# Bias-line construction collapsed to one eight-row matmul with a broadcast store, and the prompt score matmuls reordered by row half

A Trainium2 kernel in raw Bass, reviewed for correctness before it was run.

## The reference

~~~python
import math
import jax, jax.numpy as jnp
from jax import lax
import numpy as np
D_MODEL = 1024
BATCH = 1
SEQ = 512
DEPTH = 1
DEC_BATCH = 8
DEC_SEQ = 1
PAST_LEN = 2048
PAGE_SIZE = 128
HEAD_DIM = 64
N_HEADS = 8
N_KV_HEADS = 2
GROUP = N_HEADS // N_KV_HEADS
ATTN_WIDTH = N_HEADS * HEAD_DIM
KV_WIDTH = N_KV_HEADS * HEAD_DIM
POOL_WIDTH = D_MODEL - ATTN_WIDTH
POOL_WINDOWS = (2, 4, 8, 16)
POOL_GROUP = POOL_WIDTH // len(POOL_WINDOWS)
POOL_BUF = max(POOL_WINDOWS) - 1
IN_WIDTH = ATTN_WIDTH + 2 * KV_WIDTH + POOL_WIDTH
WINDOW = 128
ATTN_BLOCK = 128
N_BUCKETS = 32
MAX_EXACT = 16
REL_MAX_DIST = 128
N_EXPERTS = 32
TOP_K = 4
D_FF = D_MODEL
SWIGLU_LIMIT = 7.0
SWIGLU_ALPHA = 1.702
MOE_BLOCK = 128
EPS = 1e-6
NEG_INF = -1e30
kernel_name = "hybrid_swa_pool_moe_adaln_step"
def rms_norm(x, g):
    xf = x.astype(jnp.float32)
    y = xf * lax.rsqrt(jnp.mean(xf * xf, axis=-1, keepdims=True) + EPS)
    return (y * g.astype(jnp.float32)).astype(x.dtype)
def modulate(x, shift, scale):
    return x * (1 + scale[:, None, :]) + shift[:, None, :]
def modulation(c, w_ada, b_ada):
    return jnp.split(jax.nn.silu(c) @ w_ada + b_ada, 6, axis=-1)
def t5_bucket(rel):
    n = jnp.maximum(rel, 0)
    nf = jnp.maximum(n, 1).astype(jnp.float32)
    large = MAX_EXACT + (jnp.log(nf / MAX_EXACT) / math.log(REL_MAX_DIST / MAX_EXACT)
                         * (N_BUCKETS - MAX_EXACT)).astype(jnp.int32)
    large = jnp.minimum(large, N_BUCKETS - 1)
    return jnp.where(n < MAX_EXACT, n, large)
def attend(q, k, v, rel, valid, sinks, rel_table):
    s = jnp.einsum('...qkgd,...skd->...kgqs', q, k).astype(jnp.float32) * (HEAD_DIM ** -0.5)
    bias = rel_table[t5_bucket(rel)].astype(jnp.float32)
    bias = bias.reshape(rel.shape + (N_KV_HEADS, GROUP)).transpose(2, 3, 0, 1)
    s = jnp.where(valid[..., None, None, :, :], s + bias, NEG_INF)
    sink = jnp.broadcast_to(sinks.astype(jnp.float32).reshape(N_KV_HEADS, GROUP, 1, 1),
                            s.shape[:-1] + (1,))
    p = jax.nn.softmax(jnp.concatenate([s, sink], axis=-1), axis=-1)[..., :-1]
    return jnp.einsum('...kgqs,...skd->...qkgd', p.astype(v.dtype), v)
def swa_prompt(q, k, v, sinks, rel_table):
    B, S = q.shape[:2]
    nblk = S // ATTN_BLOCK
    qb = q.reshape(B, nblk, ATTN_BLOCK, N_KV_HEADS, GROUP, HEAD_DIM)
    kb = k.reshape(B, nblk, ATTN_BLOCK, N_KV_HEADS, HEAD_DIM)
    vb = v.reshape(B, nblk, ATTN_BLOCK, N_KV_HEADS, HEAD_DIM)
    def band(t):
        prev = jnp.concatenate([jnp.zeros_like(t[:, :1]), t[:, :-1]], axis=1)
        return jnp.concatenate([prev, t], axis=2)
    qi = jnp.arange(ATTN_BLOCK, dtype=jnp.int32)[:, None]
    si = jnp.arange(2 * ATTN_BLOCK, dtype=jnp.int32)[None, :]
    rel = qi + ATTN_BLOCK - si
    kpos = (jnp.arange(nblk, dtype=jnp.int32)[:, None] - 1) * ATTN_BLOCK + si
    valid = ((rel >= 0) & (rel < WINDOW))[None] & (kpos >= 0)[:, None, :]
    out = attend(qb, band(kb), band(vb), rel, valid, sinks, rel_table)
    return out.reshape(B, S, ATTN_WIDTH)
def swa_sample(q, k_new, v_new, cache_k, cache_v, sinks, rel_table):
    Bd, T = q.shape[:2]
    W = cache_k.shape[1]
    kk = jnp.concatenate([cache_k, k_new], axis=1)
    vv = jnp.concatenate([cache_v, v_new], axis=1)
    rel = jnp.arange(T, dtype=jnp.int32)[:, None] + W - jnp.arange(W + T, dtype=jnp.int32)[None, :]
    valid = (rel >= 0) & (rel < WINDOW)
    out = attend(q, kk, vv, rel, valid, sinks, rel_table)
    return out.reshape(Bd, T, ATTN_WIDTH), kk[:, -W:], vv[:, -W:]
def pool_mixer(ext, pos0, w_pool, pool_scale):
    B, L, C = ext.shape
    T = L - POOL_BUF
    e32 = ext.astype(jnp.float32)
    cs = jnp.concatenate([jnp.zeros((B, 1, C), jnp.float32), jnp.cumsum(e32, axis=1)], axis=1)
    hi = cs[:, POOL_BUF + 1:]
    u = e32[:, POOL_BUF:]
    pos = pos0 + jnp.arange(T, dtype=jnp.int32)
    outs = []
    for g, w in enumerate(POOL_WINDOWS):
        sl = slice(g * POOL_GROUP, (g + 1) * POOL_GROUP)
        lo = cs[:, POOL_BUF + 1 - w: POOL_BUF + 1 - w + T, sl]
        cnt = jnp.minimum(pos + 1, w).astype(jnp.float32)[None, :, None]
        d = (hi[..., sl] - lo) / cnt - u[..., sl]
        outs.append(d.astype(ext.dtype) @ w_pool[g])
    return jnp.concatenate(outs, axis=-1) * pool_scale
def moe_ffn(h, w_router, b_router, w1, b1, w2, b2):
    N, D = h.shape
    logits = (h @ w_router + b_router).astype(jnp.float32)
    topv, topi = lax.top_k(logits, TOP_K)
    gates = jax.nn.softmax(topv, axis=-1)
    NK = N * TOP_K
    flat_e = topi.reshape(NK)
    flat_g = gates.reshape(NK)
    flat_t = jnp.repeat(jnp.arange(N, dtype=jnp.int32), TOP_K)
    order = jnp.argsort(flat_e)
    se, st, sg = flat_e[order], flat_t[order], flat_g[order]
    counts = jnp.bincount(flat_e, length=N_EXPERTS)
    starts = jnp.cumsum(counts) - counts
    padded = (counts + MOE_BLOCK - 1) // MOE_BLOCK * MOE_BLOCK
    pad_end = jnp.cumsum(padded)
    pad_start = pad_end - padded
    dest = pad_start[se] + (jnp.arange(NK, dtype=jnp.int32) - starts[se])
    n_blocks = -(-NK // MOE_BLOCK) + N_EXPERTS
    P = n_blocks * MOE_BLOCK
    buf_t = jnp.zeros((P,), jnp.int32).at[dest].set(st)
    buf_g = jnp.zeros((P,), jnp.float32).at[dest].set(sg)
    block_e = jnp.minimum(jnp.searchsorted(pad_end, jnp.arange(n_blocks, dtype=jnp.int32) * MOE_BLOCK,
                                           side='right'), N_EXPERTS - 1)
    def run_block(args):
        tok, e = args
        xb = h[tok]
        gu = xb @ w1[e] + b1[e]
        gate, up = gu[:, :D_FF], gu[:, D_FF:]
        gate = jnp.minimum(gate, SWIGLU_LIMIT)
        up = jnp.clip(up, -SWIGLU_LIMIT, SWIGLU_LIMIT)
        act = (up + 1) * (gate * jax.nn.sigmoid(SWIGLU_ALPHA * gate))
        return act @ w2[e] + b2[e]
    out = lax.map(run_block, (buf_t.reshape(n_blocks, MOE_BLOCK), block_e)).reshape(P, D)
    out = out * buf_g[:, None].astype(out.dtype)
    return jnp.zeros_like(h).at[buf_t].add(out)
def mixer_inputs(x, shift, scale, norm_mix, w_in, q_norm, k_norm):
    B, T, _ = x.shape
    h = modulate(rms_norm(x, norm_mix), shift, scale)
    z = h @ w_in
    q, k, v, u = jnp.split(z, [ATTN_WIDTH, ATTN_WIDTH + KV_WIDTH, ATTN_WIDTH + 2 * KV_WIDTH], axis=-1)
    q = rms_norm(q.reshape(B, T, N_KV_HEADS, GROUP, HEAD_DIM), q_norm)
    k = rms_norm(k.reshape(B, T, N_KV_HEADS, HEAD_DIM), k_norm)
    v = v.reshape(B, T, N_KV_HEADS, HEAD_DIM)
    return q, k, v, u
def block_output(x, attn, pool, gate_mix, shift_ffn, scale_ffn, gate_ffn, w_out, norm_ffn,
                 w_router, b_router, w1, b1, w2, b2):
    x = x + gate_mix[:, None, :] * (jnp.concatenate([attn, pool], axis=-1) @ w_out)
    h = modulate(rms_norm(x, norm_ffn), shift_ffn, scale_ffn)
    B, T, D = h.shape
    y = moe_ffn(h.reshape(B * T, D), w_router, b_router, w1, b1, w2, b2).reshape(B, T, D)
    return x + gate_ffn[:, None, :] * y
def setup_inputs(seed: int = 0) -> dict:
    key = jax.random.key(seed)
    ks = jax.random.split(key, 26)
    def nrm(k, shape, scale):
        return jax.random.normal(k, shape, jnp.float32) * scale
    W_BUF = min(WINDOW, PAST_LEN)
    D = D_MODEL
    return {
        'x_prompt': nrm(ks[0], (BATCH, SEQ, D), 1.0),
        'x_sample': nrm(ks[1], (DEC_BATCH, DEC_SEQ, D), 1.0),
        'cache_k': nrm(ks[2], (DEPTH, DEC_BATCH, W_BUF, N_KV_HEADS, HEAD_DIM), 1.0),
        'cache_v': nrm(ks[3], (DEPTH, DEC_BATCH, W_BUF, N_KV_HEADS, HEAD_DIM), 1.0),
        'state_pool': nrm(ks[4], (DEPTH, DEC_BATCH, POOL_BUF, POOL_WIDTH), 1.0),
        'c_prompt': nrm(ks[5], (BATCH, D), 1.0),
        'c_sample': nrm(ks[6], (DEC_BATCH, D), 1.0),
        'rel_bias': nrm(ks[7], (N_BUCKETS, N_HEADS), 0.5),
        'norm_mix': 1.0 + nrm(ks[8], (DEPTH, D), 0.1),
        'w_ada': nrm(ks[9], (DEPTH, D, 6 * D), D ** -0.5),
        'b_ada': nrm(ks[10], (DEPTH, 6 * D), 0.02),
        'w_in': nrm(ks[11], (DEPTH, D, IN_WIDTH), D ** -0.5),
        'q_norm': 1.0 + nrm(ks[12], (DEPTH, HEAD_DIM), 0.1),
        'k_norm': 1.0 + nrm(ks[13], (DEPTH, HEAD_DIM), 0.1),
        'sinks': nrm(ks[14], (DEPTH, N_HEADS), 1.0),
        'w_pool': nrm(ks[15], (DEPTH, len(POOL_WINDOWS), POOL_GROUP, POOL_GROUP), POOL_GROUP ** -0.5),
        'pool_scale': 0.5 + nrm(ks[16], (DEPTH, POOL_WIDTH), 0.1),
        'w_out': nrm(ks[17], (DEPTH, D, D), D ** -0.5),
        'norm_ffn': 1.0 + nrm(ks[18], (DEPTH, D), 0.1),
        'w_router': nrm(ks[19], (DEPTH, D, N_EXPERTS), D ** -0.5),
        'b_router': nrm(ks[20], (DEPTH, N_EXPERTS), 0.01),
        'w1': nrm(ks[21], (DEPTH, N_EXPERTS, D, 2 * D_FF), D ** -0.5),
        'b1': nrm(ks[22], (DEPTH, N_EXPERTS, 2 * D_FF), 0.01),
        'w2': nrm(ks[23], (DEPTH, N_EXPERTS, D_FF, D), D_FF ** -0.5),
        'b2': nrm(ks[24], (DEPTH, N_EXPERTS, D), 0.01),
    }
def reference(x_prompt, x_sample, cache_k, cache_v, state_pool, c_prompt, c_sample, rel_bias,
              norm_mix, w_ada, b_ada, w_in, q_norm, k_norm, sinks, w_pool, pool_scale, w_out,
              norm_ffn, w_router, b_router, w1, b1, w2, b2):
    xp, xs = x_prompt, x_sample
    S = xp.shape[1]
    w_keep_p = min(WINDOW, S)
    nkp, nvp, npp, nks, nvs, nps = [], [], [], [], [], []
    for l in range(DEPTH):
        sh_m, sc_m, g_m, sh_f, sc_f, g_f = modulation(c_prompt, w_ada[l], b_ada[l])
        q, k, v, u = mixer_inputs(xp, sh_m, sc_m, norm_mix[l], w_in[l], q_norm[l], k_norm[l])
        attn = swa_prompt(q, k, v, sinks[l], rel_bias)
        ext = jnp.concatenate([jnp.zeros((u.shape[0], POOL_BUF, POOL_WIDTH), u.dtype), u], axis=1)
        pool = pool_mixer(ext, 0, w_pool[l], pool_scale[l])
        nkp.append(k[:, -w_keep_p:])
        nvp.append(v[:, -w_keep_p:])
        npp.append(ext[:, -POOL_BUF:])
        xp = block_output(xp, attn, pool, g_m, sh_f, sc_f, g_f, w_out[l], norm_ffn[l],
                          w_router[l], b_router[l], w1[l], b1[l], w2[l], b2[l])
        sh_m, sc_m, g_m, sh_f, sc_f, g_f = modulation(c_sample, w_ada[l], b_ada[l])
        q, k, v, u = mixer_inputs(xs, sh_m, sc_m, norm_mix[l], w_in[l], q_norm[l], k_norm[l])
        attn, k_win, v_win = swa_sample(q, k, v, cache_k[l], cache_v[l], sinks[l], rel_bias)
        ext = jnp.concatenate([state_pool[l], u], axis=1)
        pool = pool_mixer(ext, PAST_LEN, w_pool[l], pool_scale[l])
        nks.append(k_win)
        nvs.append(v_win)
        nps.append(ext[:, -POOL_BUF:])
        xs = block_output(xs, attn, pool, g_m, sh_f, sc_f, g_f, w_out[l], norm_ffn[l],
                          w_router[l], b_router[l], w1[l], b1[l], w2[l], b2[l])
    return (xp, xs, jnp.stack(nkp), jnp.stack(nvp), jnp.stack(npp),
            jnp.stack(nks), jnp.stack(nvs), jnp.stack(nps))
_drawn_inputs = setup_inputs
def setup_inputs(seed=0):
    import zlib
    import numpy as np
    out = dict(_drawn_inputs(seed))
    spreads = {}
    factors = {'b1': 8.0, 'b2': 8.0}
    for name, (base, spread) in spreads.items():
        noise = np.random.default_rng([zlib.crc32(name.encode()), seed]).standard_normal(out[name].shape)
        drawn = base * np.exp(spread * noise) if base else spread * noise
        out[name] = __import__('jax').numpy.asarray(drawn.astype(out[name].dtype))
    for name, factor in factors.items():
        out[name] = (out[name] * factor).astype(out[name].dtype)
    return out
~~~

## The kernel before

This version passed the check below.

Parts that the change does not touch are left out, as marked.

~~~python
from contextlib import ExitStack
import numpy as np
import concourse.bass as bass
from concourse import mybir
from concourse.alu_op_type import AluOpType as ALU
ACT = mybir.ActivationFunctionType
AX_X = mybir.AxisListType.X
F32, F32R, BF16, I32, U32 = (mybir.dt.float32, mybir.dt.float32r, mybir.dt.bfloat16, mybir.dt.int32,
                             mybir.dt.uint32)
P = 128
D = 1024
SEQ, NS = 512, 8
TOK = SEQ + NS
HD, NH, NKV, GROUP = 64, 8, 2, 4
AW, KVW, PW = 512, 128, 512
IN_W = AW + 2 * KVW + PW
WINDOWS = (2, 4, 8, 16)
BUF = 15
NE, TOPK, DFF = 32, 4, 1024
LIMIT, ALPHA, EPS, NEG = 7.0, 1.702, 1e-6, -1e30
TP = SEQ // P
TT = TP + 1
ROWS = [P] * TP + [NS]
TURN = [0, 1, 2, TP, 3]
KC = D // P
LINE = 3 * P - 1
UNITS, W1_UNITS = 12, 8
BIAS_BUFS = 3
RING = 13
ADA_SLOTS, ADA_MORE = 3, 3
ORDER = "CCBBCBDDADDBBCCDADCBDDADCBCBCBDD"
PINNED = 2
SPLIT = "AB"
CAP = {"A": 256, "B": 128, "C": 64, "D": 32}
ROWS_PER = {"A": 1, "B": 1, "C": 2, "D": 4}
HALVES = {"A": 4, "B": 2, "C": 1, "D": 1}
RANKED = list(range(PINNED)) + sorted(range(PINNED, NE), key=lambda p: "ABCD".index(ORDER[p]))
RANK_CAP = [CAP[ORDER[p]] for p in RANKED]
EXTRAS = 24
FAR = 4096
C_KEY, C_RANK, C_NO, C_SLOT = 0, NE, 2 * NE, 3 * NE
N_ROWS = 3 * NE + 256
# ... lines 43 to 48 left out
HB = counted([HALVES[c] for c in ORDER])
SB = counted([HALVES[c] if c in SPLIT else 0 for c in ORDER])
BB = counted([2 if c == "A" else 1 for c in ORDER])
GATHERED = [16 * sum(2 if c == "A" else 1 for c in ORDER[p % 2:p + 1:2]) for p in range(NE)]
# ... lines 53 to 60 left out
USED = {unit: n + 1 for n, unit in enumerate(pe_order())}
EARLY = [(1, u) for u in range(1, 5)]
LOADS = [(0, u) for u in range(UNITS)] + [unit for unit in pe_order() if unit[0] and unit not in EARLY]
FREED = [unit for unit in pe_order() if unit not in EARLY]
SLOT = {unit: n for n, unit in enumerate(LOADS[:RING])}
for after, unit in zip(FREED, LOADS[RING:]):
    SLOT[unit] = SLOT[after]
ALL_USED = NE * UNITS
SPLIT_UNITS = [unit for unit in pe_order() if ORDER[unit[0]] in SPLIT]
NTH = {unit: n for n, unit in enumerate(SPLIT_UNITS)}
HI = 4
def unit_dmas(p, u):
    return 2 if u < W1_UNITS and ORDER[p] == "A" else 1
def arrivals():
    total, at = [0] * RING, {}
# ... lines 76 to 79 left out
ARRIVED, SLOT_TOTAL = arrivals()
# ... lines 81 to 86 left out
def build(nc, i, o):
    m = Record()
    m.i, m.o = i, o
    with ExitStack() as ctx:
        def sem(name):
            return ctx.enter_context(nc.semaphore(name))
        m.sem = sem
        def dram(name, shape, dt):
            return nc.dram_tensor(name, shape, dt).ap()
# ... lines 96 to 104 left out
        m.bank = [ctx.enter_context(nc.psum_tensor(f"bank{b}", [P, 512], F32)) for b in range(8)]
# ... lines 106 to 135 left out
        m.dTs = small("dTs", [P, 4, NS])
        kept_end = kept[0]
        over = [over0]
        def ot(name, shape, dt=F32):
            t = at(name, shape, dt, over[0])
            over[0] += (int(np.prod(shape[1:])) * size[dt] + 31) // 32 * 32
            assert over[0] <= kept_end
            return t
        raw0 = (kept_end + 63) // 64 * 64
        SLOT_B = 2048 * 4
        m.raw = at("raw", [P, RING, 2048], F32, raw0)
        wproj0 = raw0 + 7 * SLOT_B
        m.w_in = at("w_in_sb", [P, KC, IN_W], F32, wproj0)
        m.w_out = at("w_out_sb", [P, KC, D], F32, wproj0)
        m.Kc = at("Kc", [P, NS, P], F32, raw0 + 6 * SLOT_B)
        m.relrep = at("relrep", [NE + 1, NH, P], F32, raw0 + 6 * SLOT_B)
        m.Vc = at("Vc", [P, NS, P], F32, raw0 + 6 * SLOT_B + 4096)
        H0 = raw0 + UNITS * SLOT_B
        s3 = raw0 + 3 * SLOT_B
        m.w_pool = at("w_pool_sb", [P, 4, P], F32, s3)
        m.sp = at("sp", [NS * BUF, PW], F32, s3 + 2048)
        m.spT = at("spT", [P, 4, NS, BUF], F32, s3 + 4096)
        m.oh_line = at("oh_line_sb", [NE + 1, 3 * P], F32, s3 + 6144)
        m.vrow = at("vrow", [12, P], F32, s3 + 7680)
        m.line = at("line", [P, NH, LINE], F32, raw0 + 4 * SLOT_B)
        m.late_rows = at("late_rows", [9, 4 * D], F32, raw0 + 4 * SLOT_B)
        m.crow = at("crow", [9, D], F32, raw0 + 4 * SLOT_B + 12288)
        m.ada_more = [at(f"ada_more{n}", [P, 2048], F32, H0 + place) for n, place in enumerate((81216, 89600, 41216))]
        m.bada_01 = at("bada_01", [9, 2 * D], F32, H0 + 68928)
        m.xs = at("xs", [P, TT, D], F32, H0)
        m.hT = at("hT", [P, KC, TOK], F32, H0 + 20480)
        m.mixT = at("mixT", [P, KC, TOK], F32, H0 + 20480)
        m.zero = at("zero", [P, D], F32, H0 + 37120)
        m.qT = at("qT", [P, 4, TOK], F32, H0 + 37120)
        m.kT = at("kT", [P, NKV, TOK], F32, H0 + 45440)
        m.vt = at("vt", [P, TT, KVW], F32, H0 + 49600)
        m.U = at("U", [P, 4, BUF + SEQ], F32, H0 + 52160)
        m.Us = at("Us", [P, 4, NS], F32, H0 + 60608)
        m.xn = at("xn", [P, 2, D], F32, H0 + 60736)
        m.bias = at("bias", [P, NH, 2 * P], F32, H0 + 60736)
# ... lines 176 to 179 left out
        m.Pb = (at("Pb_even", [P, NH, 2 * P], F32, H0 + 68928),
                at("Pb_odd", [P, NH, 2 * P], F32, raw0 + (UNITS - 1) * SLOT_B))
        m.zs = at("zs", [NS, 768], F32, H0 + 68928)
        m.KcT = at("KcT", [P, NS, P], F32, H0 + 78144)
# ... lines 184 to 205 left out
        m.oh_s = at("oh_s_sb", [NE + 1, P + 1], F32, H0 + 105984)
        m.relb = at("relb", [NE + 1, NH], F32, H0 + 106528)
        m.rel64 = at("rel64", [NE + 1, NS, NH], F32, H0 + 106560)
        m.kn = at("kn", [P, 2, KVW], F32, H0 + 105984)
# ... lines 210 to 230 left out
        assert r_at[0] <= H0 + 60736, r_at[0] - H0
        e_at = [raw0 + RING * SLOT_B]
        def et(name, shape, dt=F32):
            t = at(name, shape, dt, e_at[0])
            e_at[0] += (int(np.prod(shape[1:])) * size[dt] + 31) // 32 * 32
            return t
        m.rawr = [at(f"rawr{n}", [P, 2048], F32R, raw0 + n * SLOT_B) for n in range(RING)]
        m.hi = et("hi", [P, HI, 1024], F32R)
        m.xg = (et("xg_even", [P, 2, D]), et("xg_odd", [P, 1, D]))
# ... lines 240 to 301 left out
def head(nc, m):
    i, o, bank, sem = m.i, m.o, m.bank, m.sem
    sems = []
    def signal(name):
        sems.append(nc.alloc_semaphore(name=name))
# ... lines 307 to 438 left out
    ADA = 24
    CHUNKS = ADA // 2
    WHOLE = 8
    BB_ALL = 10 * 16
# ... lines 443 to 450 left out
    ada_bank = [bank[2 + c % 2] if c < 4 else bank[2 + 5 * (c % 2)] for c in range(CHUNKS)]
    def tok(t):
        return slice(t * P, t * P + ROWS[t])
    def load_unit(sp, e, p, u):
# ... lines 455 to 473 left out
    with nc.Block() as block:
        @block.sync
        def _(sp):
# ... lines 477 to 489 left out
            def store_mod(k):
                sp.wait_ge(s.mr_ready, 2 * k + 6)
                sp.dma_start(m.modd[k], m.late_rows[:, k * D:(k + 1) * D]).then_inc(s.mod_out, 16)
            for t in range(TT):
# ... lines 494 to 502 left out
            for n in range(WHOLE, ADA):
                load_ada(n)
                if n == WHOLE + 2:
                    sp.wait_ge(s.skew_out, 16)
                    sp.dma_start(m.late_rows[:], i["b_ada"][0:1, 2 * D:6 * D].to_broadcast([9, 4 * D])
                                 ).then_inc(s.bada_in, 16)
                if n in (12, 14, 16, 18):
# ... lines 510 to 513 left out
                    sp.dma_start(m.w_out[:, k:k + 2, :],
                                 i["w_out"][0, k * P:(k + 2) * P, :].rearrange("(k p) n -> p k n", p=P)
                                 ).then_inc(s.wout_in, 16)
                if n >= 15 and n % 4 == 3:
                    store_mod(n // 4 - 3)
            sp.wait_ge(s.bb_out, BB_ALL)
# ... lines 520 to 541 left out
            def store_rows(t):
                n = TURN.index(t)
                sp.wait_ge(s.h2_ready, n + 1)
                sp.dma_start(m.h2d[tok(t), :], m.h2[0:ROWS[t], n % 2, :]).then_inc(h2_free[n % 2], 16)
                sp.dma_start(y_rows(o, t), m.xs[0:ROWS[t], t, :]).then_inc(m.x1_out, 16)
            for t in TURN[:3]:
# ... lines 548 to 561 left out
        def _(gp):
# ... lines 563 to 566 left out
            gp.wait_ge(s.ident_ready, 1)
            gp.memset(m.relb[NE:NE + 1, :], 1.0).then_inc(s.pad_ready, 1)
            for dst, src in ((m.relb[0:NE, :], i["rel_bias"]),
                             (m.rel64[0:NE], i["rel_bias"].unsqueeze(1).to_broadcast([NE, NS, NH])),
                             (m.rel64[NE:NE + 1], i["sinks"].unsqueeze(1).to_broadcast([1, NS, NH])),
                             (m.oh_line[:], i["oh_line"]), (m.oh_s[:], i["oh_s"]),
                             (m.qn_bc[:], i["q_norm"].to_broadcast([P, HD])),
                             (m.kn_bc[:], i["k_norm"].to_broadcast([P, HD]))):
# ... lines 575 to 585 left out
            for n in range(4):
                gp.wait_ge(win_in[n], 16)
            gp.wait_ge(s.mr_ready, WHOLE // 2)
            gp.dma_start(m.bb[:, 0:2 * D], i["b1"][0]).then_inc(s.bb_in, 16)
            gp.dma_start(m.bb[:, 2 * D:3 * D], i["b2"][0]).then_inc(s.bb_in, 16)
            for dst, src in ((m.sinks_bc[:], i["sinks"].to_broadcast([P, NH])),
                             (m.br_bc[:], i["b_router"].to_broadcast([P, NE])),
                             (m.rec[:].rearrange("p g c -> p (g c)"),
                              i["rec"].rearrange("g c -> (g c)").unsqueeze(0).to_broadcast([P, 4 * (BUF + 1)])),
                             (m.w_pool[:], i["w_pool"][0].rearrange("g k n -> k g n")),
                             (m.sp[:], i["state_pool"][0].rearrange("b t c -> (b t) c"))):
                gp.dma_start(dst, src).then_inc(s.small_in, 16)
            for t in range(TT):
                gp.dma_start(m.yd[tok(t), :], m.zero[0:ROWS[t], :]).then_inc(s.zero_out, 16)
            gp.dma_start(sk[:, 0:P - 1], ck[:, 1:P]).then_inc(s.new_out, 16)
            gp.dma_start(sv[:, 0:P - 1], cv[:, 1:P]).then_inc(s.new_out, 16)
            gp.dma_start(su[:, 0:BUF - 1], i["state_pool"][0, :, 1:BUF]).then_inc(s.new_out, 16)
            gp.wait_ge(s.line_ready, NH)
            gp.dma_start(m.skew.rearrange("h (p n) -> p h n", n=LINE), m.line[:]).then_inc(s.skew_out, 16)
            gp.dma_start(m.Kc[:], ck.rearrange("b j g d -> j b (g d)")).then_inc(s.kv_in, 16)
            gp.dma_start(m.Vc[:], cv.rearrange("b j g d -> j b (g d)")).then_inc(s.kv_in, 16)
            gp.wait_ge(s.skew_out, 16)
            gp.wait_ge(s.x_tr, 2 * TT)
            for h in range(NH):
                src = m.skew[h, P - 1:P - 1 + P * (LINE - 1)].rearrange("(p n) -> p n", n=LINE - 1)
                gp.dma_start(m.bias[:, h, :], src[:, 0:2 * P]).then_inc(s.bias_in, 16)
            gp.wait_ge(s.bb_lo_done, 1)
            rows = m.bd.rearrange("e (s l) c -> e s l c", l=2)
            gp.dma_start(rows[:, :, 0, :], m.bb_hi[:].rearrange("e (s c) -> e s c", c=512)).then_inc(s.bb_out, 16)
            gp.dma_start(rows[:, :, 1, :], m.bb_lo[:].rearrange("e (s c) -> e s c", c=512)).then_inc(s.bb_out, 16)
            for l, part in enumerate((m.bb_hi, m.bb_lo)):
                up, down = part[:, 0:2 * D], part[:, 2 * D:3 * D].rearrange("e (q c) -> e q c", c=256)
                of = m.bd_32.rearrange("e (a q l) c -> e a l q c", a=2, l=2)[:, :, l]
                for sec in range(2):
                    cols = slice(256 * sec, 256 * sec + 256)
                    gp.dma_start(of[:, 0, :, cols], up[:, D * sec:D * sec + D].rearrange("e (q c) -> e q c", c=256)
                                 ).then_inc(s.bb_out, 16)
# ... lines 623 to 639 left out
            for g, w in enumerate(WINDOWS):
                gp.wait_ge(s.U_ready, g + 1)
                src = m.U[:, g, :]
                step, k = 1, 0
# ... lines 644 to 675 left out
            gp.iota(m.iota_e[:], pattern=[[1, NE]], base=0, channel_multiplier=0,
                    allow_small_or_imprecise_dtypes=True).then_inc(s.r_init, 1)
            gp.wait_ge(s.r_init, 4)
            gp.iota(m.tok_no[:], pattern=[[0, TT]], base=0, channel_multiplier=1,
                    allow_small_or_imprecise_dtypes=True).then_inc(s.r_init, 1)
            gp.wait_ge(s.r_init, 5)
            gp.memset(m.mask[:], 0.0).then_inc(s.r_init, 1)
# ... lines 683 to 685 left out
            gp.wait_ge(s.zeros_ready, 3)
            gp.tensor_copy(m.found[:, :, :, 0], m.tok_no[:].unsqueeze(1).to_broadcast([P, NE, TT])
                           ).then_inc(s.r_init, 1)
            gp.dma_start(m.sel[:], i["sel"]).then_inc(s.rows_in, 16)
# ... lines 690 to 692 left out
            gp.wait_ge(s.mod_out, 4 * 16)
            gp.wait_ge(s.sc_used, 4 * TP)
            gp.wait_ge(s.pm_ready, 4)
            for v, dst in ((0, m.gm_s), (2, m.g2_s), (1, m.s2_s)):
# ... lines 697 to 703 left out
            for n, t in enumerate(TURN[:3]):
                R = ROWS[t]
# ... lines 706 to 720 left out
        def _(act):
# ... lines 722 to 726 left out
            def norm_x(t):
                R = ROWS[t]
# ... lines 729 to 742 left out
            def take_x(t):
                act.wait_ge(s.x_tr, 2 * t + 1)
                R = ROWS[t]
# ... lines 746 to 752 left out
            act.wait_ge(s.ada_used, WHOLE)
            act.wait_ge(s.mr_ready, WHOLE // 2)
            act.wait_ge(s.bb_in, 32)
            nc.scalar.copy(m.bb_hi[:], m.bb[:]).then_inc(s.bb_hi_done, 1)
# ... lines 757 to 762 left out
            def take_sample_rows():
                act.wait_ge(s.bb_out, BB_ALL)
                for g, c0, c1, dst in ((0, 0, 320, m.zs[:, 0:320]), (1, 0, 320, m.zs[:, 320:640]),
                                       (2, 0, 128, m.zs[:, 640:768])):
                    nc.scalar.copy(dst, bank[3][32 * g:32 * g + NS, c0:c1]).then_inc(s.zs_ready, 1)
                nc.scalar.copy(m.uslast[:, 0:192], bank[3][64:64 + NS, 128:320]).then_inc(s.us_rows, 1)
                nc.scalar.copy(m.uslast[:, 192:512], bank[3][96:96 + NS, 0:320]).then_inc(s.us_rows, 1)
# ... lines 770 to 789 left out
            for g in range(4):
                act.wait_ge(s.u_ready, g + 1)
                if not g:
                    act.wait_ge(s.pad_ready, 3)
                nc.scalar.copy(m.U[:, g, BUF:], bank[4 + g][:]).then_inc(s.U_ready, 1)
            def exps(t, heads):
                if not heads[0]:
# ... lines 797 to 823 left out
            for t in range(TP):
# ... lines 825 to 834 left out
                nc.scalar.activation(m.mixT[:, 4 + t, 0:SEQ], bank[4][:], ACT.Copy,
                                     scale=m.vecsT[:, 8 + t:9 + t]).then_inc(s.pm_done, 1)
            take_attn(TP - 1)
            act.wait_ge(s.pms_ready, 1)
# ... lines 839 to 860 left out
            def store_rows(t):
                n = TURN.index(t)
                act.wait_ge(s.h2_ready, n + 1)
                act.dma_start(m.h2d[tok(t), :], m.h2[0:ROWS[t], n % 2, :]).then_inc(h2_free[n % 2], 16)
                act.dma_start(y_rows(o, t), m.xs[0:ROWS[t], t, :]).then_inc(m.x1_last, 16)
            def gate_exps(t):
                R = ROWS[t]
# ... lines 868 to 904 left out
        def _(v):
# ... lines 906 to 915 left out
            def mod_row(c):
# ... lines 917 to 926 left out
                if c in (8, 9):
                    step(added)
                    v.wait_ge(s.nf_in, 16)
                    added = v.scalar_tensor_tensor(row, row, 1.0, m.nf[:, c % 2 * 512:c % 2 * 512 + 512], ALU.add,
                                                   ALU.mult)
                added.then_inc(s.mr_ready, 1)
            for t in range(TT):
                R = ROWS[t]
                v.wait_ge(s.rms_ready, t + 1)
                v.reciprocal(m.rstd[0:R, t:t + 1], m.rstd[0:R, t:t + 1]).then_inc(s.rstd_ready, 1)
                if t:
                    v.wait_ge(s.x_tr, 2 * t)
                    v.tensor_copy(m.hT[:, 4:8, tok(t - 1)],
                                  bank[1][:].rearrange("p (k n) -> p k n", k=4)).then_inc(s.xT_dve, 1)
                if t in (2, TP):
                    mod_row(t // 2 - 1)
            v.wait_ge(s.x_tr, 2 * TT)
            v.tensor_copy(m.hT[:, 4:8, tok(TP)],
                          bank[1][:].rearrange("p (k n) -> p k n", k=4)[:, :, 0:NS]).then_inc(s.xT_dve, 1)
            v.wait_ge(s.small_in, 7 * 16)
            v.wait_ge(s.pad_ready, 2)
            v.tensor_copy(m.relrep[:], m.relb[:].unsqueeze(2).to_broadcast([NE + 1, NH, P])).then_inc(s.rel_ready, 1)
            mod_row(2)
            mod_row(3)
            v.wait_ge(s.mt_tr, 4)
            v.tensor_copy(m.modT[:].rearrange("p c n -> p (c n)"), bank[7][:, 0:144]).then_inc(s.modT_ready, 1)
            v.wait_ge(s.modT_ready, 1)
            v.wait_ge(s.vecs_ready, 1)
            step(v.scalar_tensor_tensor(m.g1T[:], m.modT[:, 8:16, :], 1.0,
                                        m.vecsT[:, 0:8].unsqueeze(2).to_broadcast([P, 8, 9]), ALU.add, ALU.mult))
            v.wait_ge(s.xT_act, TT)
            v.wait_ge(s.xT_dve, TT)
            for k in range(KC):
                v.tensor_scalar(m.hT[:, k, 0:SEQ], m.hT[:, k, 0:SEQ], m.g1T[:, k, 8:9], m.modT[:, k, 8:9],
                                ALU.mult, ALU.add).then_inc(s.h_ready, 1)
                if k % 2:
                    for h in (k - 1, k):
                        v.wait_ge(s.line_tr, h + 1)
                        v.tensor_copy(m.line[:, h, :], bank[6 + h % 2][:, 0:LINE]).then_inc(s.line_ready, 1)
            step(v.tensor_tensor(m.hT[:, :, SEQ:TOK], m.hT[:, :, SEQ:TOK], m.g1T[:, :, 0:NS], ALU.mult))
            v.tensor_tensor(m.hT[:, :, SEQ:TOK], m.hT[:, :, SEQ:TOK], m.modT[:, 0:8, 0:NS],
                            ALU.add).then_inc(s.h_ready, 1)
            v.wait_ge(s.bias64_tr, 1)
            v.tensor_copy(m.bias64[:], bank[6][0:64, 0:P + 1]).then_inc(s.bias64_ready, 1)
            v.wait_ge(s.bb_hi_done, 1)
            v.tensor_tensor(m.bb_lo[:], m.bb[:], m.bb_hi[:].bitcast(F32), ALU.subtract).then_inc(s.bb_lo_done, 1)
            def take_kT(t):
                v.wait_ge(s.qk_tr, t + 1)
                v.tensor_copy(m.kT[:, :, tok(t)], bank[1][:, 0:2 * P].rearrange("p (k n) -> p k n", k=2)
                              [:, :, 0:ROWS[t]]).then_inc(s.kT_ready, 1)
            for t in range(TT):
                R, zq, zk = ROWS[t], bank[4 + 2 * (t % 2)], bank[5 + 2 * (t % 2)]
                if t == TP:
                    zq, zk = m.zs[:, 0:512], m.zs[:, 512:768]
# ... lines 981 to 990 left out
                v.tensor_tensor(m.qn[0:R, :].rearrange("p (h d) -> p h d", d=HD),
                                zq[0:R, :].rearrange("p (h d) -> p h d", d=HD),
                                m.hrs[0:R, 0:NH].unsqueeze(2).to_broadcast([R, NH, HD]), ALU.mult)
                keys = m.kn[0:R, t // TP, :].rearrange("p (g d) -> p g d", d=HD)
                v.tensor_tensor(keys, zk[0:R, 0:KVW].rearrange("p (g d) -> p g d", d=HD),
                                m.hrs[0:R, NH:].unsqueeze(2).to_broadcast([R, NKV, HD]), ALU.mult).then_inc(s.kn_raw, 1)
                v.wait_ge(s.kn_raw, 2 * t + 1)
                v.tensor_tensor(m.qn[0:R, :].rearrange("p (h d) -> p h d", d=HD),
                                m.qn[0:R, :].rearrange("p (h d) -> p h d", d=HD),
                                m.qn_bc[0:R, :].unsqueeze(1).to_broadcast([R, NH, HD]), ALU.mult)
                v.tensor_tensor(keys, keys, m.kn_bc[0:R, :].unsqueeze(1).to_broadcast([R, NKV, HD]),
                                ALU.mult).then_inc(s.kn_raw, 1)
                v.wait_ge(s.kn_raw, 2 * t + 2)
# ... lines 1004 to 1021 left out
            def scores(t):
                c0 = 0 if t else P
                if not t:
                    v.wait_ge(s.bias_in, NH * 16)
                for j in range(4):
                    v.wait_ge(s.sc_ready, 4 * t + j + 1)
                    g, odd = j // 2, j % 2
                    heads = slice(4 * g + odd, 4 * g + odd + 3, 2)
                    if t >= 2:
                        v.wait_ge(s.pt_tr, 4 * (t - 2) + 2 * g + 2)
                    v.scalar_tensor_tensor(m.Pb[t % 2][:, heads, c0:],
                                           bank[4 + j][:].rearrange("p (a n) -> p a n", a=2)[:, :, c0:],
                                           HD ** -0.5, m.bias[:, heads, c0:], ALU.mult,
                                           ALU.add).then_inc(s.sc_used, 1)
            def maxima(t):
                c0 = 0 if t else P
                v.wait_ge(s.sc_used, 4 * t + 4)
                step(v.tensor_reduce(m.m8[:], m.Pb[t % 2][:, :, c0:], AX_X, ALU.max))
                step(v.tensor_tensor(m.m8[:], m.m8[:], m.sinks_bc[:], ALU.max))
                v.tensor_scalar(m.negm[:], m.m8[:], -1.0, None, ALU.mult)
# ... lines 1042 to 1048 left out
            def normed(t):
# ... lines 1050 to 1056 left out
                v.tensor_tensor(m.attn[:].rearrange("p (h d) -> p h d", d=HD),
                                bank[3][:].rearrange("p (h d) -> p h d", d=HD),
                                m.rden[:].unsqueeze(2).to_broadcast([P, NH, HD]), ALU.mult).then_inc(s.attn_ready, 1)
            v.wait_ge(s.bb_out, BB_ALL)
            v.wait_ge(s.small_in, 12 * 16)
# ... lines 1062 to 1078 left out
            for g in range(NKV):
                for q in range(GROUP):
                    src = 64 * (q % 2)
                    v.tensor_copy(m.qsT[64 * g:64 * g + 64, g, :, q],
                                  m.qT[src:src + 64, 2 * g + q // 2, SEQ:TOK]).then_inc(s.qs_ready, 1)
            v.wait_ge(s.ur_tr, 1)
            v.tensor_copy(m.ulast[:], bank[0][0:BUF, :]).then_inc(s.ur_ready, 1)
# ... lines 1086 to 1128 left out
            def gate_sum(t):
                R = ROWS[t]
                v.wait_ge(s.gate_exp, TURN.index(t) + 1)
                v.reciprocal(m.gsum[0:R, t:t + 1], m.gsum[0:R, t:t + 1]).then_inc(s.recip_ready, 1)
            def mixed(t):
# ... lines 1134 to 1136 left out
                if t in (0, TP):
                    v.wait_ge(s.bc_in if not t else s.bcs_in, 3 * 16)
                if n >= 2:
                    v.wait_ge(s.h2_tr, 2 * (n - 1))
# ... lines 1141 to 1182 left out
        def _(pe):
# ... lines 1184 to 1192 left out
            def ada(n):
                c, half = n // 2, n % 2
                pe.wait_ge(ada_in[ada_place(n)], ada_landed(n))
                if not half and c >= 2:
                    pe.wait_ge(s.mr_ready, c - 1)
                if not half and c >= 4 and c % 2:
                    pe.wait_ge(s.sc_used, 4 * min((c - 1) // 2, TP))
                for k in range(4):
                    last = mm(ada_bank[c][32 * k:32 * k + 9, :], m.cT[:, 4 * half + k, :],
                              ada_unit(n)[:, k * 512:(k + 1) * 512], start=half == 0, stop=half == 1)
                last.then_inc(s.ada_used, 1)
            def turn_x(t):
                R = ROWS[t]
# ... lines 1206 to 1214 left out
            def turn_mod(c):
                pe.wait_ge(s.mr_ready, c + 1)
                for b in range(4):
                    last = tr(bank[7][:, (4 * c + b) * 9:(4 * c + b + 1) * 9], m.mrow[:, c % 2, b * P:(b + 1) * P],
                              m.ident[0:9, 0:9])
                last.then_inc(s.mt_tr, 1)
            for t in range(TT):
                ada(t)
                if t == TP:
                    pe.wait_ge(s.vecs_ready, 1)
                    turn_mod(0)
                turn_x(t)
            ada(TT)
            turn_mod(1)
            ada(6)
            turn_mod(2)
            ada(7)
            turn_mod(3)
            def bias_line(h):
                if h >= 2:
                    pe.wait_ge(s.line_ready, h - 1)
                mm(bank[6 + h % 2][:, 0:LINE], m.relrep[:, h, :], m.oh_line[:, 0:LINE], start=True,
                   stop=True).then_inc(s.line_tr, 1)
            def turn_qk(t):
                R = ROWS[t]
                pe.wait_ge(s.qk_ready, t + 1)
                if t:
                    pe.wait_ge(s.qT_ready, t)
                    pe.wait_ge(s.kT_ready, t)
                else:
                    pe.wait_ge(s.xT_act, TT)
                    pe.wait_ge(s.xT_dve, TT)
                for c in range(4):
                    tr(bank[0][:, c * P:c * P + R], m.qn[0:R, c * P:(c + 1) * P], m.ident[0:R, 0:R])
                for g in range(NKV):
                    last = tr(bank[1][:, g * P:g * P + R], m.kd[0:R, g, :, :].rearrange("p a d -> p (a d)"),
                              m.ident[0:R, 0:R])
                last.then_inc(s.qk_tr, 1)
            pe.wait_ge(s.rel_ready, 1)
            pe.wait_ge(s.modT_ready, 1)
            for t in range(TT):
                R, b = ROWS[t], 4 + 2 * (t % 2)
                if t == 1:
                    pe.wait_ge(s.line_ready, NH)
                    mm(bank[6][0:64, 0:P + 1], m.rel64[:].rearrange("p b h -> p (b h)"), m.oh_s[:], start=True,
                       stop=True).then_inc(s.bias64_tr, 1)
                    pe.wait_ge(s.bias64_ready, 1)
                if t == TP:
                    pe.wait_ge(s.h_ready, KC + 1)
                if t == TP:
                    pe.wait_ge(s.mr_ready, 4)
                    for k in range(KC):
                        for g in range(4):
                            last = mm(bank[3][32 * g:32 * g + R, 0:320], m.hT[:, k, tok(t)],
                                      m.w_in[:, k, 320 * g:320 * g + 320], start=(k == 0), stop=(k == KC - 1))
                    last.then_inc(s.z_ready, 1)
                    turn_qk(t - 1)
                    continue
                if t >= 2:
                    pe.wait_ge(s.qk_ready, t - 1)
                    pe.wait_ge(s.vt_ready, t - 1)
                for k in range(KC):
                    if not t:
                        if not k % 2:
                            bias_line(k)
                            bias_line(k + 1)
                        pe.wait_ge(win_in[k // 2], 16)
                        pe.wait_ge(s.h_ready, k + 1)
                    mm(bank[b][0:R, :], m.hT[:, k, tok(t)], m.w_in[:, k, 0:512], start=(k == 0), stop=(k == KC - 1))
                    last = mm(bank[b + 1][0:R, 0:256], m.hT[:, k, tok(t)], m.w_in[:, k, 512:768], start=(k == 0),
                              stop=(k == KC - 1))
                last.then_inc(s.z_ready, 1)
                if t:
                    turn_qk(t - 1)
            for g in range(4):
                if not g % 2:
                    pe.wait_ge(s.vt_ready, 3 + g // 2)
                    pe.wait_ge(s.qk_ready, 3 + g // 2)
                for k in range(KC):
                    last = mm(bank[4 + g][:], m.w_in[:, k, 768 + g * P:768 + (g + 1) * P], m.hT[:, k, 0:SEQ],
                              start=(k == 0), stop=(k == KC - 1))
                last.then_inc(s.u_ready, 1)
            turn_qk(TP)
            pe.wait_ge(s.us_rows, 2)
            for g in range(4):
                last = tr(bank[3][:, g * NS:(g + 1) * NS], m.uslast[:, g * P:(g + 1) * P], m.ident[0:NS, 0:NS])
            last.then_inc(s.us_tr, 1)
            pe.wait_ge(s.qT_ready, TT)
            pe.wait_ge(s.small_in, 12 * 16)
            for g in range(4):
                last = tr(bank[0][:, g * 120:(g + 1) * 120], m.sp[:, g * P:(g + 1) * P], m.ident[0:120, 0:120])
            last.then_inc(s.sp_tr, 1)
            def score(t, banks=range(4)):
                c0 = 0 if t else P
                pe.wait_ge(s.qT_ready, t + 1)
                pe.wait_ge(s.kT_ready, t + 1)
                for j in banks:
                    if t:
                        pe.wait_ge(s.sc_used, 4 * (t - 1) + j + 1)
                    else:
                        pe.wait_ge(s.U_ready, j + 1)
                    if not j and t >= 2:
                        pe.wait_ge(s.pm_done, t - 1)
                    if j == 3 and t >= 2:
                        pe.wait_ge(s.mr_ready, 2 * t + 2)
                    g, odd = j // 2, j % 2
                    half = slice(64 * odd, 64 * odd + 64)
                    for a in range(2):
                        last = mm(bank[4 + j][:, a * 256 + c0:a * 256 + 256], m.qT[half, 2 * g + a, tok(t)],
                                  m.kT[half, g, t * P - P + c0:t * P + P], start=True, stop=True)
                    last.then_inc(s.sc_ready, 1)
            def turn_P(t, j):
                pe.wait_ge(s.p_ready, 4 * t + j + 1)
                if 4 * t + j >= 2:
                    pe.wait_ge(s.pt_ev, 4 * t + j - 1)
                else:
                    pe.wait_ge(s.spT_ready, 1)
                    pe.wait_ge(s.kT_ready, TT)
                for a in range(2):
                    for kb in range(0 if t else 1, 2):
                        last = tr(bank[j % 2][:, (2 * a + kb) * P:(2 * a + kb + 1) * P],
                                  m.Pb[t % 2][:, 2 * j + a, kb * P:(kb + 1) * P], m.ident[:])
                last.then_inc(s.pt_tr, 1)
            def values(t, j):
                pe.wait_ge(s.pt_ev, 4 * t + j + 1)
                if not j:
                    if t:
                        pe.wait_ge(s.at_ev, t)
# ... lines 1343 to 1358 left out
            for t in range(TP):
                if t + 1 < TP:
                    score(t + 1, range(3 if t else 4))
                ada(4 * t + 8)
                if not t:
                    ada(4 * t + 9)
                turn_P(t, 0)
# ... lines 1366 to 1377 left out
                pe.wait_ge(s.pooled, t + 1)
                pe.wait_ge(s.sc_used, 4 * min(t + 2, TP))
                if t:
                    pe.wait_ge(s.pm_done, t)
                mm(bank[4][:], m.w_pool[:, t, :], m.dT[:], start=True, stop=True).then_inc(s.pm_ready, 1)
                values(t, 2)
                ada(4 * t + 11)
                values(t, 3)
            turn_attn(TP - 1)
            pe.wait_ge(s.newkv_in, 32)
            pe.wait_ge(s.sc_used, 4 * TP)
            pe.wait_ge(s.pt_ev, 4 * TP)
            for half in range(2):
# ... lines 1391 to 1396 left out
            pe.wait_ge(s.wout_in, 64)
            pe.wait_ge(s.pm_done, 4)
            pe.wait_ge(s.at_ev, TP)
            def sample_scores():
                pe.wait_ge(s.dTs_ready, 4)
                pe.wait_ge(s.mr_ready, CHUNKS)
                for g in range(4):
                    last = mm(bank[2][:, g * NS:(g + 1) * NS], m.w_pool[:, g, :], m.dTs[:, g, :], start=True, stop=True)
                last.then_inc(s.pms_ready, 1)
                pe.wait_ge(s.kcT_ready, 2)
                pe.wait_ge(s.qs_ready, NH)
                pe.wait_ge(s.ur_ready, 1)
                for b in range(NS):
                    for g in range(NKV):
                        c = (b * NKV + g) * GROUP
                        last = mm(bank[1 - g][:, c:c + GROUP], m.KcT[64 * g:64 * g + 64, b, :], m.qsT[64 * g:64 * g + 64, g, b, :],
                                  start=True, stop=True)
                last.then_inc(s.s_sc, 1)
            def sample_values():
# ... lines 1416 to 1509 left out
def experts(nc, m):
# ... lines 1511 to 1530 left out
    h2d_of = {n: m.h2d.rearrange("t (h c) -> (t h) c", h=n) if n > 1 else m.h2d for n in (1, 2, 4)}
    def tok(t):
        return slice(t * P, t * P + ROWS[t])
    def by_64(rows):
# ... lines 1535 to 1574 left out
    with nc.Block() as block:
        @block.sync
        def _(sp):
# ... lines 1578 to 1609 left out
            for t in range(TP):
                sp.dma_start(m.yf[:, t, :], m.yd[tok(t), :]).then_inc(y_in[t], 16)
            sp.dma_start(m.yfs[:], by_64(m.yd[tok(TP), :])).then_inc(y_in[TP], 16)
            for t in range(TP):
                if t == 1:
# ... lines 1615 to 1825 left out
        def _(v):
# ... lines 1827 to 1833 left out
            def one_hot(p):
# ... lines 1835 to 1843 left out
                if parts == 1:
                    v.tensor_tensor(m.oh[:, :, 0:n], at.unsqueeze(2).to_broadcast([P, TT, n]),
                                    slot.unsqueeze(1).to_broadcast([P, TT, n]), ALU.is_equal).then_inc(oh_ready, 1)
                else:
                    shape = [P, TT, parts, n]
# ... lines 1849 to 1974 left out
            v.wait_ge(i_done, 2)
            v.tensor_reduce(m.slot_gate[:, 0, 0:1], bank[6][:, 8:11].unsqueeze(1), AX_X, ALU.add).then_inc(gates_ready, 1)
            one_hot(1)
            indices(1)
# ... lines 1979 to 2045 left out
        def _(pe):
# ... lines 2047 to 2128 left out
            def down_unit(c, u, slot):
# ... lines 2130 to 2145 left out
                last.then_inc(unit_used, 1)
            def three(banks, high, low, hi, lo, stop):
                for n in range(2):
                    mm(banks[n], high, hi[:, 512 * n:512 * n + 512])
# ... lines 2150 to 2287 left out
OUTS = [("y_prompt", (1, SEQ, D)), ("y_sample", (NS, 1, D)), ("new_k_prompt", (1, 1, P, NKV, HD)),
# ... lines 2289 to 2331 left out
def kernel(**inputs):
# ... lines 2333 to 2336 left out
    for name, a in {**inputs, **constants()}.items():
        a = np.ascontiguousarray(a)
        arrays[f"in_{name}"] = a
        ins[name] = nc.dram_tensor(f"in_{name}", a.shape, mybir.dt.from_np(a.dtype), kind="ExternalInput").ap()
    for name, shape in OUTS:
        outs[name] = nc.dram_tensor(f"out_{name}", shape, F32, kind="ExternalOutput").ap()
# ... lines 2343 to 2346 left out
~~~

## The change

The relative-position bias line was computed once per head, replicated over 128 partitions, and copied out eight times before the skewed store to DRAM. Now one matmul makes all eight heads as eight rows, one copy takes them to SBUF, and the store repeats each row 128 times through a zero-step source dimension. In the prompt scores, the two banks of a key/value group are interleaved, so that matmuls on partitions 0–63 and 64–127 alternate and can overlap in the array.

~~~diff
--- before.py
+++ after.py
@@ -147,18 +147,18 @@
         wproj0 = raw0 + 7 * SLOT_B
         m.w_in = at("w_in_sb", [P, KC, IN_W], F32, wproj0)
         m.w_out = at("w_out_sb", [P, KC, D], F32, wproj0)
         m.Kc = at("Kc", [P, NS, P], F32, raw0 + 6 * SLOT_B)
-        m.relrep = at("relrep", [NE + 1, NH, P], F32, raw0 + 6 * SLOT_B)
+        m.relrep = at("relrep", [NE + 1, NH], F32, raw0 + 6 * SLOT_B)
         m.Vc = at("Vc", [P, NS, P], F32, raw0 + 6 * SLOT_B + 4096)
         H0 = raw0 + UNITS * SLOT_B
         s3 = raw0 + 3 * SLOT_B
         m.w_pool = at("w_pool_sb", [P, 4, P], F32, s3)
         m.sp = at("sp", [NS * BUF, PW], F32, s3 + 2048)
         m.spT = at("spT", [P, 4, NS, BUF], F32, s3 + 4096)
         m.oh_line = at("oh_line_sb", [NE + 1, 3 * P], F32, s3 + 6144)
         m.vrow = at("vrow", [12, P], F32, s3 + 7680)
-        m.line = at("line", [P, NH, LINE], F32, raw0 + 4 * SLOT_B)
+        m.line = at("line", [NH, LINE], F32, raw0 + 4 * SLOT_B)
         m.late_rows = at("late_rows", [9, 4 * D], F32, raw0 + 4 * SLOT_B)
         m.crow = at("crow", [9, D], F32, raw0 + 4 * SLOT_B + 12288)
         m.ada_more = [at(f"ada_more{n}", [P, 2048], F32, H0 + place) for n, place in enumerate((81216, 89600, 41216))]
         m.bada_01 = at("bada_01", [9, 2 * D], F32, H0 + 68928)
@@ -599,10 +599,11 @@
                 gp.dma_start(m.yd[tok(t), :], m.zero[0:ROWS[t], :]).then_inc(s.zero_out, 16)
             gp.dma_start(sk[:, 0:P - 1], ck[:, 1:P]).then_inc(s.new_out, 16)
             gp.dma_start(sv[:, 0:P - 1], cv[:, 1:P]).then_inc(s.new_out, 16)
             gp.dma_start(su[:, 0:BUF - 1], i["state_pool"][0, :, 1:BUF]).then_inc(s.new_out, 16)
-            gp.wait_ge(s.line_ready, NH)
-            gp.dma_start(m.skew.rearrange("h (p n) -> p h n", n=LINE), m.line[:]).then_inc(s.skew_out, 16)
+            gp.wait_ge(s.line_ready, 1)
+            gp.dma_start(m.skew.rearrange("h (p n) -> h p n", n=LINE),
+                         m.line[:].unsqueeze(1).to_broadcast([NH, P, LINE])).then_inc(s.skew_out, 16)
             gp.dma_start(m.Kc[:], ck.rearrange("b j g d -> j b (g d)")).then_inc(s.kv_in, 16)
             gp.dma_start(m.Vc[:], cv.rearrange("b j g d -> j b (g d)")).then_inc(s.kv_in, 16)
             gp.wait_ge(s.skew_out, 16)
             gp.wait_ge(s.x_tr, 2 * TT)
@@ -944,9 +945,9 @@
             v.tensor_copy(m.hT[:, 4:8, tok(TP)],
                           bank[1][:].rearrange("p (k n) -> p k n", k=4)[:, :, 0:NS]).then_inc(s.xT_dve, 1)
             v.wait_ge(s.small_in, 7 * 16)
             v.wait_ge(s.pad_ready, 2)
-            v.tensor_copy(m.relrep[:], m.relb[:].unsqueeze(2).to_broadcast([NE + 1, NH, P])).then_inc(s.rel_ready, 1)
+            v.tensor_copy(m.relrep[:], m.relb[:]).then_inc(s.rel_ready, 1)
             mod_row(2)
             mod_row(3)
             v.wait_ge(s.mt_tr, 4)
             v.tensor_copy(m.modT[:].rearrange("p c n -> p (c n)"), bank[7][:, 0:144]).then_inc(s.modT_ready, 1)
@@ -958,12 +959,11 @@
             v.wait_ge(s.xT_dve, TT)
             for k in range(KC):
                 v.tensor_scalar(m.hT[:, k, 0:SEQ], m.hT[:, k, 0:SEQ], m.g1T[:, k, 8:9], m.modT[:, k, 8:9],
                                 ALU.mult, ALU.add).then_inc(s.h_ready, 1)
-                if k % 2:
-                    for h in (k - 1, k):
-                        v.wait_ge(s.line_tr, h + 1)
-                        v.tensor_copy(m.line[:, h, :], bank[6 + h % 2][:, 0:LINE]).then_inc(s.line_ready, 1)
+                if k == 1:
+                    v.wait_ge(s.line_tr, 1)
+                    v.tensor_copy(m.line[:], bank[6][0:NH, 0:LINE]).then_inc(s.line_ready, 1)
             step(v.tensor_tensor(m.hT[:, :, SEQ:TOK], m.hT[:, :, SEQ:TOK], m.g1T[:, :, 0:NS], ALU.mult))
             v.tensor_tensor(m.hT[:, :, SEQ:TOK], m.hT[:, :, SEQ:TOK], m.modT[:, 0:8, 0:NS],
                             ALU.add).then_inc(s.h_ready, 1)
             v.wait_ge(s.bias64_tr, 1)
@@ -1229,13 +1229,10 @@
             ada(6)
             turn_mod(2)
             ada(7)
             turn_mod(3)
-            def bias_line(h):
-                if h >= 2:
-                    pe.wait_ge(s.line_ready, h - 1)
-                mm(bank[6 + h % 2][:, 0:LINE], m.relrep[:, h, :], m.oh_line[:, 0:LINE], start=True,
-                   stop=True).then_inc(s.line_tr, 1)
+            def bias_lines():
+                mm(bank[6][0:NH, 0:LINE], m.relrep[:], m.oh_line[:, 0:LINE], start=True, stop=True).then_inc(s.line_tr, 1)
             def turn_qk(t):
                 R = ROWS[t]
                 pe.wait_ge(s.qk_ready, t + 1)
                 if t:
@@ -1254,9 +1251,9 @@
             pe.wait_ge(s.modT_ready, 1)
             for t in range(TT):
                 R, b = ROWS[t], 4 + 2 * (t % 2)
                 if t == 1:
-                    pe.wait_ge(s.line_ready, NH)
+                    pe.wait_ge(s.line_ready, 1)
                     mm(bank[6][0:64, 0:P + 1], m.rel64[:].rearrange("p b h -> p (b h)"), m.oh_s[:], start=True,
                        stop=True).then_inc(s.bias64_tr, 1)
                     pe.wait_ge(s.bias64_ready, 1)
                 if t == TP:
@@ -1274,11 +1271,10 @@
                     pe.wait_ge(s.qk_ready, t - 1)
                     pe.wait_ge(s.vt_ready, t - 1)
                 for k in range(KC):
                     if not t:
-                        if not k % 2:
-                            bias_line(k)
-                            bias_line(k + 1)
+                        if not k:
+                            bias_lines()
                         pe.wait_ge(win_in[k // 2], 16)
                         pe.wait_ge(s.h_ready, k + 1)
                     mm(bank[b][0:R, :], m.hT[:, k, tok(t)], m.w_in[:, k, 0:512], start=(k == 0), stop=(k == KC - 1))
                     last = mm(bank[b + 1][0:R, 0:256], m.hT[:, k, tok(t)], m.w_in[:, k, 512:768], start=(k == 0),
@@ -1307,23 +1303,26 @@
             def score(t, banks=range(4)):
                 c0 = 0 if t else P
                 pe.wait_ge(s.qT_ready, t + 1)
                 pe.wait_ge(s.kT_ready, t + 1)
-                for j in banks:
-                    if t:
-                        pe.wait_ge(s.sc_used, 4 * (t - 1) + j + 1)
-                    else:
-                        pe.wait_ge(s.U_ready, j + 1)
-                    if not j and t >= 2:
-                        pe.wait_ge(s.pm_done, t - 1)
-                    if j == 3 and t >= 2:
-                        pe.wait_ge(s.mr_ready, 2 * t + 2)
-                    g, odd = j // 2, j % 2
-                    half = slice(64 * odd, 64 * odd + 64)
+                for g in range(2):
+                    pair = [j for j in banks if j // 2 == g]
+                    for j in pair:
+                        if t:
+                            pe.wait_ge(s.sc_used, 4 * (t - 1) + j + 1)
+                        else:
+                            pe.wait_ge(s.U_ready, j + 1)
+                        if not j and t >= 2:
+                            pe.wait_ge(s.pm_done, t - 1)
+                        if j == 3 and t >= 2:
+                            pe.wait_ge(s.mr_ready, 2 * t + 2)
                     for a in range(2):
-                        last = mm(bank[4 + j][:, a * 256 + c0:a * 256 + 256], m.qT[half, 2 * g + a, tok(t)],
-                                  m.kT[half, g, t * P - P + c0:t * P + P], start=True, stop=True)
-                    last.then_inc(s.sc_ready, 1)
+                        for j in pair:
+                            half = slice(64 * (j % 2), 64 * (j % 2) + 64)
+                            last = mm(bank[4 + j][:, a * 256 + c0:a * 256 + 256], m.qT[half, 2 * g + a, tok(t)],
+                                      m.kT[half, g, t * P - P + c0:t * P + P], start=True, stop=True)
+                            if a:
+                                last.then_inc(s.sc_ready, 1)
             def turn_P(t, j):
                 pe.wait_ge(s.p_ready, 4 * t + j + 1)
                 if 4 * t + j >= 2:
                     pe.wait_ge(s.pt_ev, 4 * t + j - 1)
~~~

## The check

The check is the build for the chip, then a run in the instruction-level simulator with its race detector on. The run must end, and the outputs must be finite and agree with the reference within bounds. The ways it can end:

A. it passes
B. a data race: two accesses to the same memory (SBUF, PSUM or DRAM) that nothing orders, a PSUM bank conflict among them
C. a semaphore race: a wait that different increments can meet, or an increment or clear that is not ordered with a wait and can change what the wait sees
D. deadlock or hang: instructions wait on each other for ever, whether the build finds the cycle, the simulator stops, or the run times out
E. NaN or inf turns up in an output or on the way
F. wrong values: finite, but they differ from the reference by more than the check allows
G. a read of memory that was never written or still holds another tile's data, or an access out of bounds
H. the build refuses the kernel: no space, an operand or instruction that the hardware rules do not allow, or a check of the builder such as low-precision accumulation
I. the chip stops the program with an error

## The review, before the run

**Line semaphores.** `line_tr` and `line_ready` now rise once each, and every visible wait asks for 1: gp before the skew store, PE at `t == 1`, DVE at `k == 1`. A leftover wait for `NH` in an omitted part would hang, but the omitted parts are stated to be untouched and all known consumers are in the diff. PE issues `bias_lines()` before it waits on `win_in[0]` or `h_ready`. DVE's wait on `line_tr` at `k == 1` therefore has no cycle.

**What the weaker wait no longer implies.** `line_ready >= NH` used to come after all eight `hT` steps; now it comes after two. Each later gp action needs its own ordering.
- The skew store reads `m.line`, written by the copy that raises `line_ready`. Safe.
- `Kc` overwrites `relrep` at `raw0 + 6 * SLOT_B`. The chain is PE read, `line_tr`, DVE copy, `line_ready`, gp. Safe. `Vc` starts 4096 bytes later, and `w_in` begins at slot 7.
- The `bias` loads overwrite `xn` at `H0 + 60736`. gp still waits `x_tr` to `2 * TT`, and DVE also passed `xT_act` and `xT_dve` before the loop. Safe.
- SP writes `late_rows` over `line` only after `skew_out` reaches 16. The old `line` took 12256 bytes, the new one 1532, so it stays clear of `crow` at +12288.

**Bank 6.** `bank[6][0:NH, 0:LINE]` is written by PE, read by DVE after `line_tr`, and next written by the bias64 matmul after `line_ready >= 1`. Tile 1 then takes banks 6 and 7. Bank 6 is held by `bias64_ready`; bank 7's last reader is the `modT` copy, held by `modT_ready`. No collision.

**Shapes and values.** `relrep` [33, 8] against `oh_line` [33, 383] gives [8, 383], which fits a bank. Row h is the line that every partition formerly held for head h. The copy starts at partition 0 on both sides and fills all 383 columns. `oh_line` and `relb` are covered by `small_in >= 7 * 16` and `pad_ready >= 2` before `rel_ready`. The region `kn` shares with `relb`, `oh_s` and `rel64` is still guarded by `bias64_tr`.

**Skew DMA.** Both sides are [8, 128, 383]. The source steps partitions only in dim 0 and repeats with step 0 in dim 1; the Trainium skill's DMA page allows a source to repeat. The destination names each element once and covers all of `skew`. There are 1024 runs of 1532 bytes, as before, over at most eight engines, so it may be slower. The software path still posts the full 16. The build accepting a zero-step SBUF source is the least proven point; DRAM sources with the same form already work for `rel64`.

**Score order.** For each `t`, `sc_ready` still rises once per bank in order j = 0, 1, 2, 3. The increment sits on the `a == 1` matmul, after that bank's `a == 0`; PE finishes matmuls in order. With `range(3)` the second pair is `[2]`; a separate bank-3 call gives an empty first pair and `[3]`, so nothing is lost or counted twice.

The hoisted waits ask for `sc_used` up to `4 * (t - 1) + 4`, which depends on scores of `t - 1`, already issued. The `pt_tr` that DVE's `scores(t - 1)` needs is at most that from tile `t - 3`. At `t = 0` the waits are on `U_ready`, which ACT raises independently. `mr_ready` applies only to j = 3 with `t >= 2`, a call where it stands alone. No deadlock.

**PSUM in the interleave.** Row half 0 writes banks 4 and 6, row half 1 banks 5 and 7, so two row tiles never write one bank at once. Each matmul has `start=True` on disjoint columns and accumulates nothing; cleared bits do not touch data. DVE may read bank 4 while PE writes bank 5, which is allowed.

**Least trust:** the broadcast skew store, then the ordering dropped with the old `line_ready` count.

A 91%, B 3%, C 1%, D 2%, E 0.3%, F 1%, G 0.5%, H 1%, I 0.2%.
Forecast: A.

## The result

The version passed the check. It also gave the right result on a Trainium2 chip.

## Which parts matter

Each of these was run through the same check:

- the change without its part at lines 160 to 604 (from `m.line = at("line", [P, NH, LINE], F32, raw0 + 4 * SLOT_B)`) of the kernel before: was refused by the build ("AssertionError: tensor_copy partition size mismatch: AP[0] has 128 partitions, AP[1] has 8 partitions /   line 2341, in kernel: build(nc, ins, outs) /   line 298, in build: head_sems = head(nc, m)")

## Why

The broadcast store holds because source and destination are both [8, 128, 383]. The source `m.line[:].unsqueeze(1).to_broadcast([NH, P, LINE])` steps partitions in its first dimension only and repeats the row with step 0 in the second. The destination `m.skew.rearrange("h (p n) -> h p n", n=LINE)` names each element once.

The later read of row p of head h starts at 127 + 382p, which is 383p + (127 − p). It therefore starts at element 127 − p of the p-th copy and ends at most at element 382, so it needs exactly 128 intact copies. Keeping the old order `"h (p n) -> p h n"` would have put [128, 8, 383] against [8, 128, 383]; not run.

The one part run covers the shape. Without the part at lines 160 to 604, the build stopped with "tensor_copy partition size mismatch: AP[0] has 128 partitions, AP[1] has 8 partitions". The tile `line` and its copy from `bank[6][0:NH, 0:LINE]` must therefore change together. That run ended in the build and says nothing about ordering. The old `gp.wait_ge(s.line_ready, NH)`, kept beside a single increment, could never have been met; not run.

`line_ready` used to reach 8 after all eight `hT` steps and now reaches 1 after two, so everything gp does next may start earlier. Each reuse among the printed lines has its own chain:
- `Kc` lies over `relrep`. The matmul that reads `relrep` raises `line_tr`, DVE waits for it and raises `line_ready`, and gp waits for that.
- `bias` lies over `xn`. gp still has `gp.wait_ge(s.x_tr, 2 * TT)`, and `x_tr` does not depend on the changed count.
- `late_rows` lies over `line`, and its 16384 bytes also cover `crow` at +12288. SP waits for `skew_out` at 16. That is reached only after `bias_lines()`, which PE issues after `pe.wait_ge(s.modT_ready, 1)`. The readers of `crow` are among the lines left out; the race detector reported nothing there.

Bank 6 has one line matmul, one copy and then the bias64 matmul, held by `pe.wait_ge(s.line_ready, 1)`. Tile 1 of the projection reuses bank 6 after `bias64_ready`. Bank 7 is next written in that same tile, after PE's wait for `modT_ready`. With only one line matmul, the old rotation waits on `line_ready` have nothing left to guard.

In the scores, `sc_ready` still rises once per bank in the order j = 0, 1, 2, 3, because `if a:` puts the increment on the second matmul of each bank. DVE waits for `4 * t + j + 1` before it reads bank `4 + j`. Had the increment sat on the first matmul, DVE could have read half-written columns; not run.

For `t >= 1` the `sc_used` waits moved ahead of a pair reach at most `4 * (t - 1) + 4` and depend on scores that PE has already issued. At `t = 0` the moved waits are on `U_ready`, which ACT raises from projections that PE has already issued. So they add no cycle. With `range(3)` the second pair is `[2]`, and nothing is counted twice.

Where a call holds both banks of a pair, the interleave alternates partitions 0–63 and 64–127 on every matmul. For tiles 2 and 3 the call with `range(3)` leaves `[2]` alone, and its two matmuls both use partitions 0–63. The Trainium skill's PSUM page says that unordered writes from different row tiles of one tiling mode into one bank and quadrant collide. Here even j writes banks 4 and 6 and odd j writes banks 5 and 7, so neighbouring row tiles always write different banks.

The values keep the same contraction over 33 rows. Row h of the new product is what every partition of head h held before.

The evidence does not settle whether either half is faster. The score reorder was not run on its own, and no run removed a single wait.

## On a chip

The version also gave the right result on a Trainium2 chip, so for that run the broadcast source and the interleaved row halves are correct beyond the simulator. Neither run shows timing: the Trainium skill's DMA page ties the number of engines to the outermost dimension, which is now 8 instead of 128 on the source side of the skew store, and the cost of that was not measured.

## The review in hindsight

The forecast was right. The deciding step was to ask what the weaker `line_ready` wait had been implying and then to find a separate chain for each later action of gp, rather than only to match counts of increments and waits. The score review was decided by locating the increment on the `a == 1` matmul and by giving odd and even j different banks.

One gap is real. For `crow` the review said only that `line` "stays clear of `crow` at +12288". The load that matters is `late_rows`, which is 16384 bytes long, covers `crow`, and can now be released earlier through `skew_out`. The shapes `[9, 4 * D]` and `[9, D]` show that overlap. The printed lines put the load after `modT_ready`; the readers of `crow` are left out, and the check passed, so the outcome does not change.

The place given least trust, a zero-step SBUF source, was accepted by the build and gave right values.

## What to carry to other kernels

When a counted wait is lowered because fewer steps raise the semaphore, list everything that came to be ordered by the old count, including other buffers that later loads cover, and find another chain for each. When a tile loses its partition replication, change its allocation, the copy into it and the store out of it together; here leaving the allocation and store behind was refused by the build. When matmuls of two row halves are interleaved, check that no matmul of one half can overlap a matmul of the other half in the same PSUM bank, and that each completion increment sits on the last matmul of its bank or on a later one, since PE finishes matmuls in order.
